# A change to a kernel

A Trainium2 kernel in raw Bass. Each change is traced through the code before it is run; then its result is given, and at the end why.

## The inputs

From the reference program:

~~~python
D_MODEL = 1024
BATCH = 1
SEQ = 512
DEPTH = 1
CONV_DIM = 1024
CONV_WIDTH = 3
DIFF_HEADS = 8
DIFF_HEAD_DIM = 64
DIFF_V_DIM = 2 * DIFF_HEAD_DIM
Q_BLOCK = 128
N_BUCKETS = 32
MAX_DISTANCE = 128
MEM_LEN = 256
CROSS_HEADS = 4
CROSS_HEAD_DIM = D_MODEL // CROSS_HEADS
PEER_HEADS = 8
N_KEYS = 128
N_EXPERTS = N_KEYS * N_KEYS
PEER_TOPK = 16
PEER_DK = 256
PEER_DK_HALF = PEER_DK // 2
PEER_CHUNK = 128
IN_SPLITS = [CONV_DIM, CONV_DIM, CONV_DIM,
             DIFF_HEADS * 2 * DIFF_HEAD_DIM,
             DIFF_HEADS * 2 * DIFF_HEAD_DIM,
             DIFF_HEADS * DIFF_V_DIM,
             D_MODEL, D_MODEL]
IN_COLS = sum(IN_SPLITS)
DEPTH_2 = 2
CHUNK = 64
QBLOCK = 128
HEAD_DIM = 64
HEADS_A = 8
HEADS_B = 8
WIDTH_A = HEADS_A * HEAD_DIM
WIDTH_B = HEADS_B * HEAD_DIM
D_MIX = WIDTH_A + WIDTH_B
IDX_HEADS = 8
IDX_DIM = 64
TOPK_MAX = 256
ALPHA = (2.0 * DEPTH_2) ** 0.25
DN_BETA = (8.0 * DEPTH_2) ** -0.25
LN_EPS = 1e-5
N_IN = int(sum(SPLIT_SIZES))
def setup_inputs(seed=0):
    out = dict(first_inputs(seed))
    for name, value in second_inputs(seed + 1).items():
        if name != "x":
            out[name + "_2"] = value
    return out
def setup_inputs(seed=0):
    import zlib
    import numpy as np
    out = dict(_drawn_inputs(seed))
    spreads = {}
    factors = {'norm_mix_g': 2.723,
     'lambda_q1': 5.779,
     'lambda_k2': 8.0,
     'subln_g': 6.757,
     'norm_cross_g': 8.0,
     'norm_mem_g': 8.0,
     'norm_ffn_g': 8.0,
     'w_pq': 4.505,
     'sub_keys': 4.523,
     'peer_u': 4.987,
     'peer_v': 4.486,
     'final_g': 2.83,
     'rel_bias_2': 8.0}
    for name, (base, spread) in spreads.items():
        noise = np.random.default_rng([zlib.crc32(name.encode()), seed]).standard_normal(out[name].shape)
        drawn = base * np.exp(spread * noise) if base else spread * noise
        out[name] = __import__('jax').numpy.asarray(drawn.astype(out[name].dtype))
    for name, factor in factors.items():
        out[name] = (out[name] * factor).astype(out[name].dtype)
    return out
~~~

## The kernel

This version passes the check below. Parts that the changes do not touch are left out, as marked.

~~~python
import math
from contextlib import ExitStack
import numpy as np
import concourse.bass as bass
from concourse import mybir
P = 128
S = 512
T = S // P
D = 1024
KC = D // P
BANK = 512
MEM = 256
MT = MEM // P
HEADS = 8
DH = 64
# ... lines 16 to 23 left out
PAIRS = HEADS // 2
# ... lines 25 to 29 left out
NEG = -1.0e30
REMOVED = -3.0e38
# ... lines 32 to 41 left out
ROW_W = [P * (j + 1) for j in range(T)]
# ... lines 43 to 46 left out
    def __init__(self, names, sem, of=""):
# ... lines 48 to 61 left out
def product(nc, out, lhsT, rhs, chunks=KC):
    return accumulate(nc, out, [pair for c in range(chunks)
                                for pair in three_passes(lambda part: lhsT(part, c), lambda part: rhs(part, c))])
# ... lines 65 to 79 left out
    def sb(what, shape, dtype=F32):
        return ctx.enter_context(nc.sbuf_tensor(f"{name}_{what}", shape, dtype))
    def banks():
        return ctx.enter_context(nc.psum_tensor(f"{name}_banks", [P, 8, BANK], F32))
    def sem(what):
        own.append(nc.alloc_semaphore(f"{name}_{what}"))
        return own[-1]
# ... lines 87 to 95 left out
    half = N_BUCKETS // 2
# ... lines 97 to 99 left out
def setup_stage(nc, A, m):
    ctx, sb, banks, sem = stage(nc, "setup")
    with ctx:
        ps = banks()
# ... lines 104 to 107 left out
        tri, ones = sb("tri", [P, P]), sb("ones", [P, P])
# ... lines 109 to 116 left out
        half = ROW // 2
        with nc.Block() as block:
            @block.sync
            def _(sp):
# ... lines 121 to 124 left out
                for n, name in enumerate(("lambda_q1", "lambda_k1", "lambda_q2", "lambda_k2")):
                    sp.dma_start(lam_vec[:, n, :], A[name].to_broadcast([P, DH])).then_inc(lam_loaded, 16)
# ... lines 127 to 129 left out
            def _(pool):
# ... lines 131 to 133 left out
                nc.gpsimd.memset(ones[:, :], -1.0).then_inc(filled, 1)
# ... lines 135 to 145 left out
                nc.gpsimd.tensor_copy(m.neg_ones[:, :], ones[:, :])
# ... lines 147 to 178 left out
def norm_stage(nc, name, m, src, tiles, gain, nat, dst_t, ahead=(), first_rows=None):
    split = len(dst_t.shape) == 4
    ctx, sb, banks, sem = stage(nc, name)
    with ctx:
        ps = banks()
        g = sb("gain", [P, D])
        squares = sb("squares", [P, 2, D])
        total, mean, rms, inv = (sb(n, [P, tiles]) for n in ("total", "mean", "rms", "inv"))
        gain_loaded, squared, mean_ready = sem("gain_loaded"), sem("squared"), sem("mean_ready")
        rms_ready, inv_ready, normed, turned = sem("rms_ready"), sem("inv_ready"), sem("normed"), sem("turned")
        high_ready = sem("high_ready")
        ahead_loaded, ahead_high = [sem(f"ahead{n}_loaded") for n in range(len(ahead))], sem("ahead_high")
        def half_tile(part, t, n):
            chunks, tokens = slice(n * KC // 2, (n + 1) * KC // 2), slice(t * P, (t + 1) * P)
            return dst_t[:, part, chunks, tokens] if split else dst_t[:, chunks, tokens]
        def turned_half(t, n):
            return ps[:, 2 * t + n, :].rearrange("p (c q) -> p c q", q=P)
        with nc.Block(no_gpsimd_drain=first_rows is not None) as block:
            @block.sync
            def _(sp):
                sp.dma_start(g[:, :], gain.to_broadcast([P, D])).then_inc(gain_loaded, 16)
# ... lines 200 to 227 left out
            def _(dve):
# ... lines 229 to 231 left out
                nc.vector.reciprocal(inv[:, :], rms[:, :]).then_inc(inv_ready, 1)
                dve.wait_ge(gain_loaded, 16)
                dve.wait_ge(inv_ready, 1)
                for t in range(tiles):
                    nc.vector.scalar_tensor_tensor(out=tile_of(nat, t), in0=src[:, t, :], scalar=inv[:, t:t + 1], in1=g[:, :],
                                                   op0=ALU.mult, op1=ALU.mult).then_inc(normed, 1)
# ... lines 238 to 246 left out
            def _(pe):
                for t in range(tiles):
                    pe.wait_ge(normed, t + 1)
# ... lines 250 to 256 left out
def diff_attention_stage(nc, A, m, h_t, w, parts, heads_out):
    ctx, sb, banks, sem = stage(nc, "diff")
    Q, K, V, O, TURN, LOGIT = 0, 1, 2, 3, (2, 4), (5, 6, 7)
    w_in = chunked(A["w_in"][0])
    with ctx:
        ps = banks()
# ... lines 263 to 266 left out
        neg_top, total, inv = (sb(n, [P, T, 2]) for n in ("neg_top", "total", "inv"))
# ... lines 268 to 274 left out
        with nc.Block() as block:
            @block.sync
            def _(sp):
# ... lines 278 to 287 left out
                def spread(n, heads):
                    source = m.bias_rows[n, heads, :].unsqueeze(1).to_broadcast([heads.stop - heads.start, P, ROW])
                    sp.dma_start((m.table1, m.table2)[n][heads, :, :], source).then_inc(m.tables_spread, 16)
# ... lines 291 to 294 left out
                spread(0, slice(0, 1))
# ... lines 296 to 298 left out
                spread(0, slice(1, HEADS))
                spread(1, slice(0, HEADS))
# ... lines 301 to 310 left out
            def _(pe):
                def project(n, bank, h, first):
# ... lines 313 to 318 left out
                    product(nc, ps[:, bank, :], lambda part, c: parts[n][:, part, c, :], lambda part, c: h_t[:, part, c, :])\
# ... lines 320 to 445 left out
            def _(dve):
                def softmax(h):
                    dve.wait_ge(bias_loaded, 16 * (h + 1))
                    for j in range(T):
                        row = slice(ROW_AT[j], ROW_AT[j] + ROW_W[j])
# ... lines 451 to 457 left out
                def mix(h, first):
                    dve.wait_ge(exp_done, T * (h + 1))
                    nc.vector.reciprocal(inv[:, :, :], total[:, :, :]).then_inc(inv_ready, 1)
                    dve.wait_ge(inv_ready, h + 1)
                    nc.vector.tensor_scalar(inv[:, :, 1], inv[:, :, 1], m.lam[:, 0:1], None, ALU.mult).then_inc(share_ready, 1)
                    dve.wait_ge(share_ready, h + 1)
                    for j in range(T):
                        row = slice(ROW_AT[j], ROW_AT[j] + ROW_W[j])
                        nc.vector.tensor_scalar(prob[:, 1, row], prob[:, 1, row], inv[:, j, 1:2], None, ALU.mult).then_inc(scaled, 1)
                    if not first:
                        dve.wait_ge(turned, T * h)
                    for j in range(T):
                        row = slice(ROW_AT[j], ROW_AT[j] + ROW_W[j])
                        dve.wait_ge(scaled, T * h + j + 1)
                        nc.vector.scalar_tensor_tensor(out=mixed[:, row], in0=prob[:, 0, row], scalar=inv[:, j, 0:1],
# ... lines 473 to 482 left out
def head_norm_stage(nc, A, m, heads_out, attn_t):
    ctx, sb, banks, sem = stage(nc, "headnorm")
    with ctx:
        ps = banks()
        g = sb("gain", [P, 1])
        squares = sb("squares", [P, T, D])
        total, mean, rms, inv = (sb(n, [P, T * HEADS]) for n in ("total", "mean", "rms", "inv"))
        gain_loaded, squared, mean_ready, rms_ready = sem("gain_loaded"), sem("squared"), sem("mean_ready"), sem("rms_ready")
        summed, step, normed, turned, high_ready = sem("summed"), sem("step"), sem("normed"), sem("turned"), sem("high_ready")
        groups = heads_out[:, :, :].rearrange("p t (h e) -> p (t h) e", e=P)
        with nc.Block() as block:
# ... lines 494 to 507 left out
            def _(dve):
# ... lines 509 to 515 left out
                nc.vector.reciprocal(inv[:, :], rms[:, :]).then_inc(step, 1)
                dve.wait_ge(step, 1)
                nc.vector.tensor_scalar(inv[:, :], inv[:, :], 1.0 - LAM_INIT, None, ALU.mult).then_inc(step, 1)
                dve.wait_ge(step, 2)
                for t in range(T):
                    tile = slice(t * HEADS, (t + 1) * HEADS)
                    nc.vector.tensor_tensor(groups[:, tile, :], groups[:, tile, :], inv[:, tile].unsqueeze(2).to_broadcast([P, HEADS, P]), ALU.mult)\
                        .then_inc(normed, 1)
# ... lines 524 to 529 left out
            def _(pe):
                for t in range(T):
                    pe.wait_ge(normed, t + 1)
# ... lines 533 to 536 left out
def conv_stage(nc, A, m, h_t, gate_w, gate_parts, conv_t):
    ctx, sb, banks, sem = stage(nc, "conv")
    WIDTH = 3
    w_in = chunked(A["w_in"][0])
    with ctx:
        ps = banks()
# ... lines 543 to 557 left out
        with nc.Block() as block:
# ... lines 559 to 578 left out
            def _(pe):
                def products(i, first):
                    for n, read in ((C, gate_copied), (X, u_ready), (B, conv_done)):
# ... lines 582 to 585 left out
                        product(nc, ps[:, n, :], lambda part, c: parts[n][:, part, c, :], lambda part, c: h_t[:, part, c, :]).then_inc(s.done[n], 1)
# ... lines 587 to 661 left out
def merge_stage(nc, A, m, h_t, gate_w, gate_parts, conv_t, attn_t, merged_t):
    ctx, sb, banks, sem = stage(nc, "merge")
# ... lines 664 to 667 left out
    with ctx:
        ps = banks()
# ... lines 670 to 679 left out
        with nc.Block() as block:
# ... lines 681 to 699 left out
            def _(pe):
                def products(i, first):
                    for n in range(4):
# ... lines 703 to 709 left out
                        product(nc, ps[:, n, :], lambda part, c: parts[n][:, part, c, :], lambda part, c: sources[n][2][:, part, c, :]).then_inc(s.done[n], 1)
# ... lines 711 to 773 left out
def residual_stage(nc, name, m, src_t, weights, ahead=()):
    ctx, sb, banks, sem = stage(nc, name)
    HALF = D // 2
    view = chunked(weights)
    with ctx:
        ps = banks()
# ... lines 780 to 782 left out
        with nc.Block() as block:
# ... lines 784 to 800 left out
            def _(dve):
                for n in range(2):
                    for t in range(T):
                        dve.wait_ge(done, T * n + t + 1)
                        part = m.x[:, t, n * HALF:(n + 1) * HALF]
                        nc.vector.tensor_tensor(part, part, ps[:, 2 * t + n, :], ALU.add)
# ... lines 807 to 812 left out
def quarters(sb, begun=None):
# ... lines 814 to 822 left out
def load_quarters(sp, s, w, view, begun=None):
# ... lines 824 to 848 left out
def half_products(nc, pe, s, ps, parts, src_t, done, begun=None):
    def chunk_product(n, c, t):
        pairs = three_passes(lambda part: src_t[:, part, c, t * P:(t + 1) * P], lambda part: parts[n, c // (KC // 2)][:, part, c % (KC // 2), :])
# ... lines 852 to 869 left out
def cross_stage(nc, A, m, h_t, mem_t, w, parts, out_t):
    ctx, sb, banks, sem = stage(nc, "cross")
    DC = CROSS_DH // P
    Q, K, LOGIT, V, TURN = (0, 1), 2, (3, 4), 5, (6, 7)
    OUT = (5, 3)
    views = cross_views(A)
    with ctx:
        ps = banks()
        q_t, k_t, v = sb("q_t", [P, DC, S]), sb("k_t", [P, DC, MEM]), sb("v", [P, MT, CROSS_DH])
        prob, prob_t = sb("prob", [P, T, MEM]), sb("prob_t", [P, MT, S])
        neg_top, total, inv = (sb(n, [P, T]) for n in ("neg_top", "total", "inv"))
# ... lines 881 to 884 left out
        with nc.Block() as block:
# ... lines 886 to 899 left out
            def _(pe):
                def project_qk(h, first):
# ... lines 902 to 904 left out
                    for d in range(DC):
                        last = product(nc, ps[:, Q[d], :], lambda part, c: parts["q"][:, part, c, d * P:(d + 1) * P], lambda part, c: h_t[:, part, c, :])
# ... lines 907 to 910 left out
                    for d in range(DC):
                        last = product(nc, ps[:, K, d * MEM:(d + 1) * MEM], lambda part, c: parts["k"][:, part, c, d * P:(d + 1) * P],
                                       lambda part, c: mem_t[:, part, c, :])
# ... lines 914 to 925 left out
                def project_v(h, first=False):
                    if not first:
                        pe.wait_ge(s.split["v"], h)
                    for b in range(MT):
                        last = product(nc, ps[:, V, b * CROSS_DH:(b + 1) * CROSS_DH], lambda part, c: mem_t[:, part, c, b * P:(b + 1) * P],
                                       lambda part, c: parts["v"][:, part, c, :])
# ... lines 932 to 1012 left out
            def _(dve):
                def softmax(h):
# ... lines 1015 to 1019 left out
                    nc.vector.reciprocal(inv[:, :], total[:, :]).then_inc(inv_ready, 1)
                    dve.wait_ge(inv_ready, h + 1)
                    for t in range(T):
                        nc.vector.tensor_scalar(prob[:, t, :], prob[:, t, :], inv[:, t:t + 1], None, ALU.mult).then_inc(scaled, 1)
# ... lines 1024 to 1057 left out
    at = m.experts[:, t, h * TOPK + k:h * TOPK + k + 1]
    nc.gpsimd.indirect_dma_start(row_buffer(m, r), None, A["peer_rows"], bass.IndirectOffsetOnAxis(ap=at, axis=0))\
        .then_inc(m.row_loaded[SLOT_OF[r]], 16)
class Routing:
# ... lines 1062 to 1091 left out
    def choose(self, nc, dve, m, h, t, shifted_used=None, kept=None):
# ... lines 1093 to 1109 left out
        nc.vector.tensor_tensor(self.pairs[:, :, :], top[:, 0, :].unsqueeze(2).to_broadcast(shape),
                                top[:, 1, :].unsqueeze(1).to_broadcast(shape), ALU.add)
# ... lines 1112 to 1124 left out
        nc.vector.tensor_tensor(m.shifted[:, t, :], best[:, :], best[:, 0:1].to_broadcast([P, TOPK]), ALU.subtract).then_inc(self.shifted_ready, 1)
# ... lines 1126 to 1132 left out
        nc.vector.tensor_tensor(hot[:, :, :, :].rearrange("p c k i -> p (c k) i"),
                                digit_id[:, :, :].rearrange("p c k -> p (c k)").unsqueeze(2).to_broadcast(shape),
                                m.iota16[:, :].unsqueeze(1).to_broadcast(shape), ALU.is_equal)
        dve.drain()
        nc.vector.tensor_tensor(hot[:, :, :, :], hot[:, :, :, :], self.top_id[:, :, :].unsqueeze(2).to_broadcast([P, 2, TOPK, TOPK]), ALU.mult)
# ... lines 1138 to 1142 left out
def opening_stage(nc, A, m, cross_t):
    ctx, sb, banks, sem = stage(nc, "opening")
    HALF = D // 2
    NEAR = 2 * P
    view = chunked(A["w_co"][0])
    with ctx:
        ps = banks()
# ... lines 1150 to 1152 left out
        total, mean, rms, inv = (sb(n, [P, 2]) for n in ("total", "mean", "rms", "inv"))
# ... lines 1154 to 1156 left out
        added, squared, mean_ready, rms_ready = sem("added"), sem("squared"), sem("mean_ready"), sem("rms_ready")
        inv_ready, normed, turned, h_ready = sem("inv_ready"), sem("normed"), sem("turned"), sem("h_ready")
# ... lines 1159 to 1163 left out
        with nc.Block() as block:
            @block.sync
            def _(sp):
# ... lines 1167 to 1172 left out
                sp.dma_start(g[:, :], A["norm_ffn_g"].to_broadcast([P, D])).then_inc(gain_loaded, 16)
# ... lines 1174 to 1176 left out
            def _(pool):
                for c in range(KC):
                    for n in range(2):
                        pool.wait_ge(high, 2 * c + n + 1)
                        whole, part = w[n, c // 4], parts[n, c // 4]
                        low_part(nc.gpsimd, part[:, LOW, c % 4, :], whole[:, c % 4, :], part[:, HIGH, c % 4, :]).then_inc(split, 1)
            @block.scalar
            def _(act):
                def squares(t):
                    act.wait_ge(added, t + 1)
# ... lines 1187 to 1215 left out
            def _(dve):
                def add(t):
                    dve.wait_ge(done, t + 1)
                    x = m.x[:, t, :].rearrange("p (a b) -> p a b", a=2)
                    nc.vector.tensor_tensor(x, x, ps[:, 2 * t:2 * t + 2, :], ALU.add).then_inc(added, 1)
# ... lines 1221 to 1223 left out
                def scale(t):
                    dve.wait_ge(rms_ready, t + 1)
                    nc.vector.reciprocal(inv[:, t:t + 1], rms[:, t:t + 1]).then_inc(inv_ready, 1)
# ... lines 1227 to 1229 left out
                    nc.vector.scalar_tensor_tensor(out=nat[:, t, :], in0=m.x[:, t, :], scalar=inv[:, t:t + 1], in1=g[:, :],
                                                   op0=ALU.mult, op1=ALU.mult).then_inc(normed, 1)
# ... lines 1232 to 1241 left out
            def _(pe):
                def add_chunk(t, n, c):
                    pairs = three_passes(lambda part: cross_t[:, part, c, t * P:(t + 1) * P], lambda part: parts[n, c // 4][:, part, c % 4, :])
# ... lines 1245 to 1251 left out
                def turn(t):
                    pe.wait_ge(normed, t + 1)
# ... lines 1254 to 1278 left out
def peer_stage(nc, A, m, h_t, nat):
    ctx, sb, banks, sem = stage(nc, "peer")
# ... lines 1281 to 1284 left out
    NT = len(tiles)
# ... lines 1286 to 1290 left out
    Q, KEYS, SCORES, ACC = (0, 1), 2, (2, 3), (4, 6)
# ... lines 1292 to 1298 left out
    with ctx:
        ps = banks()
# ... lines 1301 to 1304 left out
        total, inv = sb("total", [P, T]), sb("inv", [P, T])
# ... lines 1306 to 1313 left out
        with nc.Block(no_gpsimd_drain=True) as block:
# ... lines 1315 to 1335 left out
            def _(pe):
                def query(h, c):
# ... lines 1338 to 1341 left out
                    made = accumulate(nc, ps[:, Q[c], :], [(w[:, k, c * P:(c + 1) * P], h_t[:, k, :]) for k in range(KC)])
                    if c == 1:
                        made.then_inc(q_done, 1)
# ... lines 1345 to 1427 left out
            def _(dve):
                def softmax(h, n):
                    two = slice(2 * n, 2 * n + 2)
# ... lines 1431 to 1433 left out
                    nc.vector.reciprocal(inv[:, two], total[:, two]).then_inc(norm, 1)
                    dve.wait_ge(norm, 2 * (2 * h + n) + 2)
                    nc.vector.tensor_tensor(m.gates[:, two, h * TOPK:(h + 1) * TOPK], powers[:, two, :],
                                            inv[:, two].unsqueeze(2).to_broadcast([P, 2, TOPK]), ALU.mult).then_inc(gates_ready, 1)
# ... lines 1438 to 1480 left out
                weigh(UNITS * LOTS - 1)
                add_unit(UNITS - 1)
QA, KA, VA, GA, QB, KB, VB, GB, QI = (n * S for n in range(9))
KI = QI + HEADS * DH
# ... lines 1485 to 1490 stand in the diff
        return [(kind, "q", p), (kind, "k", p)]
    def quarters_of(kind, name):
        return [(kind, name, b) for b in range(4)]
    return [("kI",)] + [("qI", n) for n in range(4)] + quarters_of(STICK, "v") + pair(STICK, 0) + quarters_of(STICK, "g") \
# ... lines 1495 to 1498 left out
def weight_block(w_in, w_out, name):
# ... lines 1500 to 1510 left out
    else:
        col = FIRST_COL[name[0]][name[1]]
        block = by_chunk[2 * name[2]:2 * name[2] + 2, :, col:col + HALF]
# ... lines 1514 to 1518 left out
class Layout:
    def __init__(self, tiles):
        first, last = tiles[0], tiles[-1]
        self.stick, at = {}, 0
# ... lines 1523 to 1526 left out
        self.cols = at
        self.row, at = {}, 0
# ... lines 1529 to 1531 left out
        assert at == self.cols <= BANK
# ... lines 1533 to 1541 left out
def layer_points(tiles):
    NT = len(tiles)
# ... lines 1544 to 1562 left out
        whole, so_far, self.at, self.lots, dotted = sum(w for _, w in points), 0, {}, {}, 0
# ... lines 1564 to 1569 left out
def group_stage(nc, A, m, number, out):
    ctx, sb, banks, sem = stage(nc, f"group{number}")
    tiles = GROUPS[number]
    first, last, NT = tiles[0], tiles[-1], len(tiles)
    OLD = first * P
    NQ = NT * P
# ... lines 1576 to 1579 left out
    SC = lay.cols
    bg = Background(next_tiles, tiles)
    WS = 6
    UNITS = 2 * PAIRS
    SCORES = HEADS * len(searched)
    jobs = input_jobs(tiles)
# ... lines 1586 to 1591 stand in the diff
    def local(t):
        return slice((t - first) * P, (t - first + 1) * P)
    def pair_banks(u):
        return 2 + 2 * (u % 2)
    with ctx:
        ps = banks()
# ... lines 1598 to 1604 stand in the diff
        work = sb("work", [P, 3, 2, SC])
        share = sb("share", [P, NT, HALF])
        suffix = sb("suffix", [P, 2, 2 * P]) if NT == 1 else None
        bias = sb("bias", [P, 2, 2, SC])
        score, keep = sb("score", [P, max(len(searched), 1), ROW_W[last]]), sb("keep", [P, SC])
# ... lines 1610 to 1612 left out
        stats, moments = sb("stats", [P, NT, 2, 6]), sb("moments", [P, NT, 2])
        var, log_var, inv = sb("var", [P, NT]), sb("log_var", [P, NT]), sb("inv", [P, NT])
# ... lines 1615 to 1618 left out
        head_w_loaded, affine_loaded, stored = sem("head_w_loaded"), sem("affine_loaded"), sem("stored")
        key_i_loaded, kept, k_kept = sem("key_i_loaded"), sem("kept"), [sem(f"k_kept{n}") for n in range(3)]
        k_loaded, values_loaded = [sem(f"k_loaded{n}") for n in range(3)], [sem(f"values_loaded{n}") for n in range(2)]
        bias_loaded = [sem(f"bias_loaded{n}") for n in range(2)]
        proj_done, proj_copied, out_used, out_done = sem("proj_done"), sem("proj_copied"), sem("out_used"), sem("out_done")
        scored, rectified, summed, keep_ready, bias_ready = sem("scored"), sem("rectified"), sem("summed"), sem("keep_ready"), sem("bias_ready")
# ... lines 1625 to 1630 stand in the diff
        with nc.Block(no_gpsimd_drain=True) as block:
            @block.sync
            def _(sp):
                def load_block(n):
# ... lines 1635 to 1646 left out
                            sp.wait_ge(proj_done, job_at[l, "pair", PAIRS * name[0] + name[2]] + 1)
                        else:
                            sp.wait_ge(proj_done, job_at[l, f"{name[1]}{name[0]}", last] + 1)
                    l, b = divmod(n, BLOCKS)
# ... lines 1651 to 1661 stand in the diff
                    sp.dma_start(values[half][:, 0:first, :], m.value_store[l, half, 0:first].rearrange("t p n -> p t n")).then_inc(values_loaded[half], 16)
                def load_old_key_i(l):
                    if l and SCORES:
                        sp.wait_ge(scored, SCORES * l)
# ... lines 1666 to 1688 left out
                def pairs_of(l, b):
                    for u in range(UNITS):
                        kind, p = divmod(u, PAIRS)
                        if b == WEIGHTS.index((kind, "k", p)):
                            if first and u + 1 < UNITS:
                                load_old_keys(l, u + 1)
                            elif first and l + 1 < LAYERS:
# ... lines 1696 to 1704 stand in the diff
                    load_old_values(0, STICK)
                    load_old_keys(0, 0)
                    load_old_values(0, SPARSE)
                for n in range(2, WS):
# ... lines 1709 to 1739 left out
                sp.wait_ge(normed, 2 * NT * (LAYERS + 1))
# ... lines 1741 to 1748 left out
            def _(pool):
# ... lines 1750 to 1758 left out
                def add_keep(l, p):
# ... lines 1760 to 1762 left out
                    nc.gpsimd.tensor_tensor(bias[:, n % 2, :, :], bias[:, n % 2, :, :], keep[:, :].unsqueeze(1).to_broadcast([P, 2, SC]), ALU.add)\
# ... lines 1764 to 1779 left out
            def _(pe):
# ... lines 1781 to 1784 left out
                    return ps[:, n % 2, :]
                def copied(job):
                    pe.wait_ge(proj_copied, job_at[job] + 1)
                def weights_of(l, *name):
# ... lines 1789 to 1794 stand in the diff
                    bank = start(("x", t, n) if l == 0 else (l - 1, "x", t, n))
                    pe.wait_ge(normed, 2 * NT * l + 2 * (t - first) + n + 1)
                    for c in range(4):
                        made = nc.tensor.transpose(bank[:, c * P:(c + 1) * P], m.x[:, t, n * HALF + c * P:n * HALF + (c + 1) * P], m.ident[:, :])
                    made.then_inc(proj_done, 1)
                def index_keys(l):
                    bank = start((l, "kI"))
                    made = turned_product(bank[:, 0:NQ], weights_of(l, "kI"))
                    if l == 0:
                        pe.wait_ge(head_w_loaded, 16)
                    if searched:
                        for t in tiles:
                            at = NQ + (t - first) * HEADS
                            made = accumulate(nc, bank[:, at:at + HEADS], [(x_t[:, c, local(t)], head_w[:, l, c, :]) for c in range(KC)])
                    made.then_inc(proj_done, 1)
                def index_queries(l, n):
                    bank = start((l, "qI", n))
                    for k in range(2):
                        made = turned_product(bank[:, k * NQ:(k + 1) * NQ], weights_of(l, "qI", 2 * n + k))
                    made.then_inc(proj_done, 1)
# ... lines 1815 to 1826 left out
                def natural(l, name, half):
                    for t in tiles:
                        bank = start((l, f"{name}{half}", t))
                        for b in range(4):
                            w = weights_of(l, half, name, b)
                            for c in range(2):
                                made = nc.tensor.matmul(bank, x_t[:, 2 * b + c, local(t)], w[:, c * HALF:(c + 1) * HALF],
                                                        start=b == 0 and c == 0, stop=b == 3 and c == 1)
                        made.then_inc(proj_done, 1)
                def pair(l, u):
                    bank = start((l, "pair", u))
                    for k, name in enumerate("qk"):
                        made = turned_product(bank[:, k * NQ:(k + 1) * NQ], weights_of(l, u // PAIRS, name, u % PAIRS))
                    made.then_inc(proj_done, 1)
# ... lines 1841 to 1845 left out
                def stick_logits(l, u):
# ... lines 1847 to 1854 left out
                    for i in range(last + 1):
                        t = max(i, first)
                        at, width = lay.stick[i, t], (last - t + 1) * P
                        for e in range(2):
                            rows = slice(e * DH, (e + 1) * DH)
                            nc.tensor.matmul(bank(e)[:, at:at + width], k_t[rows, n % 3, i * P:(i + 1) * P], q_t[rows, n % 2, (t - first) * P:NQ],
                                             start=i == 0, stop=False, skip_group_check=True)
                    for e in range(2):
                        for t in tiles:
                            at = lay.stick[t, t]
                            made = nc.tensor.matmul(bank(e)[:, at:at + P], m.ident[:, :], m.not_before[:, :], start=False, stop=False, skip_group_check=True)
                    made.then_inc(logits_done, 1)
                def tails(l, u):
                    pe.wait_ge(soft_ready, PAIRS * l + u + 1)
                    for e in range(2):
# ... lines 1870 to 1874 left out
                        if NT == 2:
                            made = later(P, soft[:, 2 * P:3 * P])
                        else:
                            later(0, suffix[:, e, 0:(last - 1) * P])
                            made = later((last - 1) * P, soft[:, last * P:(last + 1) * P])
                    made.then_inc(tail_done, 1)
                def stick_out(l, u):
# ... lines 1882 to 1888 left out
                    for t in tiles:
                        for e in range(2):
                            cols = slice((2 * u + e) * DH, (2 * u + e + 1) * DH)
                            made = accumulate(nc, ps[:, O_BANK[STICK, t], cols],
                                              [(work[:, 1, e, lay.stick[i, t]:lay.stick[i, t] + P], values[STICK][:, i, cols]) for i in range(t + 1)])
                    made.then_inc(attended, 1)
                def sparse_logits(l, u):
# ... lines 1896 to 1901 left out
                    for t in tiles:
                        for e in range(2):
                            rows = slice(e * DH, (e + 1) * DH)
                            made = nc.tensor.matmul(ps[:, pair_banks(u) + e, lay.row[t]:lay.row[t] + ROW_W[t]], q_t[rows, n % 2, local(t)],
                                                    k_t[rows, n % 3, 0:ROW_W[t]], start=True, stop=True)
                    made.then_inc(logits_done, 1)
                def turn_weights(l, u):
                    pe.wait_ge(prob_ready, PAIRS * l + u - PAIRS + 1)
                    for e in range(2):
                        for b in range(SC // P):
                            made = nc.tensor.transpose(ps[:, pair_banks(u) + e, b * P:(b + 1) * P], work[:, u % 2, e, b * P:(b + 1) * P], m.ident[:, :])
                    made.then_inc(turned, 1)
                def sparse_out(l, u):
# ... lines 1915 to 1921 left out
                    for t in tiles:
                        for e in range(2):
                            cols = slice((2 * p + e) * DH, (2 * p + e + 1) * DH)
                            at = lay.row[t]
                            made = accumulate(nc, ps[:, O_BANK[SPARSE, t], cols],
                                              [(work[:, 2, e, at + b * P:at + (b + 1) * P], values[SPARSE][:, b, cols]) for b in range(t + 1)])
                    made.then_inc(attended, 1)
                def turn_mix(l, half):
                    for n, t in enumerate(tiles):
                        bank = start((l, f"mix{half}", t))
                        pe.wait_ge(gated, NT * (2 * l + half) + n + 1)
                        for c in range(4):
                            made = nc.tensor.transpose(bank[:, c * P:(c + 1) * P], mix[:, n, half * HALF + c * P:half * HALF + (c + 1) * P], m.ident[:, :])
                        made.then_inc(proj_done, 1)
                def output(l):
                    copied((l, "mix1", last))
                    for c in range(KC):
                        w = weights_of(l, "out", c)
                        for n, t in enumerate(tiles):
                            for half in range(2):
                                made = nc.tensor.matmul(ps[:, 2 + 2 * n + half, :], mix_t[:, c, local(t)], w[:, half * HALF:(half + 1) * HALF],
                                                        start=c == 0, stop=c == KC - 1)
                            if c == KC - 1:
# ... lines 1945 to 1950 stand in the diff
                            turn_input(l, t, n)
                    copied(("x", last, 1) if l == 0 else (l - 1, "x", last, 1))
                    index_keys(l)
                    index_queries(l, 0)
# ... lines 1955 to 1969 left out
                    for u in range(PAIRS, UNITS):
# ... lines 1971 to 1975 left out
                        if u == PAIRS:
                            natural(l, "g", SPARSE)
                        sparse_out(l, u)
                        if u == PAIRS:
# ... lines 1980 to 1985 stand in the diff
                    ready = bg.lots[point]
                    for lot in range(done, ready):
                        act.wait_ge(dotted, bg.LOT * (lot + 1))
                        if lot >= bg.RING:
# ... lines 1990 to 2001 left out
                def inverse_roots(count):
# ... lines 2003 to 2005 left out
                    nc.scalar.activation(inv[:, :], log_var[:, :], ACT.Exp, scale=-0.5).then_inc(inv_ready, 1)
# ... lines 2007 to 2051 left out
                def gates(l, half, done):
# ... lines 2053 to 2056 left out
                    for n, t in enumerate(tiles):
# ... lines 2058 to 2060 left out
                        nc.scalar.activation(mix[:, n, half * HALF:(half + 1) * HALF], bank, ACT.Copy)
# ... lines 2062 to 2067 left out
                def sparse_weights(l, u):
                    n = PAIRS * l + u - PAIRS
                    for e in range(2):
                        for k, t in enumerate(tiles):
# ... lines 2072 to 2074 left out
                            made = nc.scalar.activation(row, row, ACT.Exp, scale=-1.0, bias=neg_top[:, u % 2, e, k:k + 1], accum_out=total[:, k, h:h + 1])
                    made.then_inc(prob_ready, 1)
# ... lines 2077 to 2088 left out
                for n, t in enumerate(tiles):
                    made = nc.scalar.activation(mix[:, n, :], m.x[:, t, :], ACT.Square, accum_out=inv[:, n:n + 1])
                    made.then_inc(squared, 1)
# ... lines 2092 to 2150 left out
            def _(dve):
# ... lines 2152 to 2180 left out
                            add(n - bg.LAG)
                    return max(done, bg.at[point])
                def scale_input():
                    for n in range(NT):
# ... lines 2185 to 2195 stand in the diff
                    t = searched[si]
                    row = score[:, si, 0:ROW_W[t]]
                    head = weight[:, t - first, h:h + 1]
                    dve.wait_ge(rectified, count + 1)
# ... lines 2200 to 2216 left out
                def keep_found():
                    for si, t in enumerate(searched):
                        at = lay.row[t]
                        made = nc.vector.tensor_scalar(keep[:, at:at + ROW_W[t]], score[:, si, 0:ROW_W[t]], REMOVED, NEG, ALU.not_equal, ALU.mult)
                    made.then_inc(keep_ready, 1)
                def soft(l, u):
# ... lines 2223 to 2225 left out
                    made = nc.vector.scalar_tensor_tensor(out=near, in0=ps[:, pair_banks(u):pair_banks(u) + 2, 0:SC], scalar=0.0, in1=near,
                                                          op0=ALU.max, op1=ALU.add)
                    if NT == 1:
                        dve.drain()
                        later = near[:, :, last * P:(last + 1) * P]
                        for i in range(last - 1, 0, -1):
                            into = suffix[:, :, (i - 1) * P:i * P]
                            made = nc.vector.tensor_tensor(into, near[:, :, i * P:(i + 1) * P], later, ALU.add)
# ... lines 2234 to 2236 left out
                    made.then_inc(soft_ready, 1)
                def apply_gates(l, half):
                    for n, t in enumerate(tiles):
                        count = NT * (2 * l + half) + n
                        part = mix[:, n, half * HALF:(half + 1) * HALF]
                        dve.wait_ge(gate_step, 2 * count + 2)
                        nc.vector.tensor_tensor(part, part, share[:, n, :], ALU.mult).then_inc(gate_ready, 1)
                def gated_stick(l):
                    dve.wait_ge(attended, UNITS * l + PAIRS)
                    dve.wait_ge(gate_ready, NT * (2 * l + 1))
                    for n, t in enumerate(tiles):
                        part = mix[:, n, 0:HALF]
                        nc.vector.tensor_tensor(part, part, ps[:, O_BANK[STICK, t], :], ALU.mult).then_inc(gated, 1)
                def shares(l):
# ... lines 2251 to 2253 left out
                    for n in range(NT):
                        part = mix[:, n, HALF:D].rearrange("p (h e) -> p h e", e=DH)
                        nc.vector.tensor_tensor(part, part, inv_total[:, n, :].unsqueeze(2).to_broadcast([P, HEADS, DH]), ALU.mult)
                    dve.drain()
                def gated_sparse(l):
                    dve.wait_ge(attended, UNITS * (l + 1))
                    for n, t in enumerate(tiles):
                        part = mix[:, n, HALF:D]
                        nc.vector.tensor_tensor(part, part, ps[:, O_BANK[SPARSE, t], :], ALU.mult).then_inc(gated, 1)
                def shift(l, u):
# ... lines 2264 to 2274 left out
                    for e in range(2):
                        for k, t in enumerate(tiles):
                            row = slice(lay.row[t], lay.row[t] + ROW_W[t])
# ... lines 2278 to 2280 left out
                def add_output(l):
                    for n, t in enumerate(tiles):
                        dve.wait_ge(out_done, NT * l + n + 1)
                        for half in range(2):
                            part = m.x[:, t, half * HALF:(half + 1) * HALF]
                            nc.vector.scalar_tensor_tensor(out=part, in0=part, scalar=ALPHA, in1=ps[:, 2 + 2 * n + half, :], op0=ALU.mult, op1=ALU.add)\
                                .then_inc(added, 1)
                        for half in range(2):
                            dve.wait_ge(added, 2 * (NT * l + n) + half + 1)
                            nc.vector.bn_stats(stats[:, n, half, :], m.x[:, t, half * HALF:(half + 1) * HALF])
                        dve.drain()
                        nc.vector.bn_aggr(moments[:, n, :], stats[:, n, :, :])
# ... lines 2293 to 2310 stand in the diff
                    nc.vector.memset(keep[0:CHUNK, CHUNK:P], NEG)
                done = rows((0, "first"), done)
                scale_input()
                each = DSA_TOPK // 8 // PAIRS
                for l in range(LAYERS):
# ... lines 2316 to 2373 left out
    def sb(name, shape, dtype=F32):
        return ctx.enter_context(nc.sbuf_tensor(name, shape, dtype))
# ... lines 2376 to 2468 left out
~~~

## The check

Each version is built for the chip and then run in the instruction-level simulator with its race detector on. The run must end, and the outputs must be finite and agree with the reference within bounds. A version can fail by a data race, a semaphore race, a deadlock, NaN or inf, wrong values, a read of memory that it has not written, or a refusal by the build. The simulator fills memory that was never written with NaN and refuses most reads of bytes that still belong to an earlier tile. The race detector takes semaphore waits and drains, with what follows from them, as order. Queue order serves between TensorE's matmuls and transposes, except in the row-tile case below; on another engine it does not order a compute instruction's write after an earlier compute instruction's read, whatever the distance. It also counts as data races, when nothing orders them, two engines on one PSUM bank and 32-partition quadrant, reads included; two matmuls from different row tiles of one tiling mode into one bank and quadrant; and two Pool instructions in which different Q7 cores both read or both write the same 16 partitions, the cores being counted from each operand's start partition. A wait on an engine's compute instruction covers its earlier compute instructions. Most reads of SBUF or PSUM bytes last written under another tensor's name are refused, padding included.

## Change 1, to the kernel above

~~~diff
--- before.py
+++ after.py
@@ -1485,6 +1485,7 @@
 WI = KI + DH
 HALF = D // 2
 STICK, SPARSE = 0, 1
+GAIN_AT, SHIFT_AT, FINAL_AT = 0, 32, 64
 FIRST_COL = {STICK: {"q": QA, "k": KA, "g": GA, "v": VA}, SPARSE: {"q": QB, "k": KB, "g": GB, "v": VB}}
 def weight_order():
     def pair(kind, p):
@@ -1586,6 +1587,7 @@
     for l in range(LAYERS):
         jobs += [(l,) + job for job in layer_jobs(tiles)] + ([(l,) + job for job in input_jobs(tiles)] if l + 1 < LAYERS else [])
     job_at = {job: n for n, job in enumerate(jobs)}
+    GAIN_BANK, SHIFT_BANK = 6, 4 if NT == 1 else 2
     O_BANK = {(half, t): 6 + (n if NT == 2 else half) for half in range(2) for n, t in enumerate(tiles)}
     def block_at(l, *name):
         return l * BLOCKS + WEIGHTS.index(name)
@@ -1598,7 +1600,7 @@
         ring = sb("ring", [P, WS, D])
         head_w = sb("head_w", [P, LAYERS, KC, HEADS])
         x_t, mix_t, mix = sb("x_t", [P, KC, NQ]), sb("mix_t", [P, KC, NQ]), sb("mix", [P, NT, D])
-        affine = sb("affine", [P, 2, D])
+        affine, ones = sb("affine", [FINAL_AT + 1, D]), sb("ones", [FINAL_AT + 1, P])
         key_i, query_i = sb("key_i", [P, (last + 1) * P]), sb("query_i", [P, 4, NQ])
         q_t, k_t = sb("q_t", [P, 2, NQ]), sb("k_t", [P, 3, (last + 1) * P])
         values = [sb(f"values{half}", [P, last + 1, HALF]) for half in range(2)]
@@ -1625,6 +1627,7 @@
         logits_done, soft_step, soft_ready, tail_done, weighted = sem("logits_done"), sem("soft_step"), sem("soft_ready"), sem("tail_done"), sem("weighted")
         shifted, prob_ready, turned, turn_copied, attended = sem("shifted"), sem("prob_ready"), sem("turned"), sem("turn_copied"), sem("attended")
         gate_step, gate_ready, gated = sem("gate_step"), sem("gate_ready"), sem("gated")
+        ones_ready, final_loaded, affine_ready = sem("ones_ready"), sem("final_loaded"), sem("affine_ready")
         added, var_ready, inv_step, inv_ready, scaled, normed = sem("added"), sem("var_ready"), sem("inv_step"), sem("inv_ready"), sem("scaled"), sem("normed")
         squared = sem("squared")
         dotted, gelu_done, weighed = sem("dotted"), sem("gelu_done"), sem("weighed")
@@ -1651,11 +1654,9 @@
                     sp.dma_start(ring[:, n % WS, :], A["weights_2"][l, b]).then_inc(w_loaded[n % WS], 16)
                 def load_affine(l):
                     if l:
-                        sp.wait_ge(normed, 2 * NT * (l + 1))
-                    else:
-                        sp.wait_ge(normed, 2 * NT)
-                    sp.dma_start(affine[:, 0, :], A["ln_g_2"][l:l + 1, :].to_broadcast([P, D])).then_inc(affine_loaded, 16)
-                    sp.dma_start(affine[:, 1, :], A["ln_b_2"][l:l + 1, :].to_broadcast([P, D])).then_inc(affine_loaded, 16)
+                        sp.wait_ge(affine_ready, l + 1)
+                    sp.dma_start(affine[GAIN_AT:GAIN_AT + 1, :], A["ln_g_2"][l:l + 1, :]).then_inc(affine_loaded, 16)
+                    sp.dma_start(affine[SHIFT_AT:SHIFT_AT + 1, :], A["ln_b_2"][l:l + 1, :]).then_inc(affine_loaded, 16)
                 def load_old_values(l, half):
                     if l:
                         sp.wait_ge(attended, UNITS * (l - 1) + PAIRS * (half + 1))
@@ -1696,9 +1697,9 @@
                                 load_old_keys(l + 1, 0)
                             if keeps and u:
                                 store_keys(l, u - 1)
+                sp.dma_start(affine[FINAL_AT:FINAL_AT + 1, :], A["final_g"].unsqueeze(0)).then_inc(final_loaded, 16)
                 for n in range(2):
                     load_block(n)
-                sp.dma_start(affine[:, 0, :], A["final_g"].unsqueeze(0).to_broadcast([P, D])).then_inc(affine_loaded, 16)
                 sp.dma_start(head_w[:, :, :, :], A["head_weights_2"]).then_inc(head_w_loaded, 16)
                 if first:
                     load_old_key_i(0)
@@ -1789,6 +1790,17 @@
                     n = block_at(l, *name)
                     pe.wait_ge(w_loaded[n % WS], 16 * (n // WS + 1))
                     return ring[:, n % WS, :]
+                def spread(at, bank):
+                    for half in range(2):
+                        made = nc.tensor.matmul(ps[:, bank + half, :], ones[at:at + 1, :], affine[at:at + 1, half * HALF:(half + 1) * HALF],
+                                                start=True, stop=True)
+                    return made
+                def spread_affine(l):
+                    pe.wait_ge(affine_loaded, 32 * (l + 1))
+                    spread(GAIN_AT, GAIN_BANK)
+                    if NT == 2:
+                        pe.wait_ge(added, 2 * NT * l + 2)
+                    spread(SHIFT_AT, SHIFT_BANK).then_inc(affine_ready, 1)
                 def turned_product(into, w):
                     return accumulate(nc, into, [(w[:, c * P:(c + 1) * P], x_t[:, c, :]) for c in range(KC)])
                 def turn_input(l, t, n):
@@ -1945,6 +1957,9 @@
                                 made.then_inc(out_done, 1)
                         if c < KC - 1:
                             made.then_inc(out_used, 1)
+                pe.wait_ge(ones_ready, 1)
+                pe.wait_ge(final_loaded, 16)
+                spread(FINAL_AT, GAIN_BANK).then_inc(affine_ready, 1)
                 for l in range(LAYERS):
                     for t in tiles:
                         for n in range(2):
@@ -1980,6 +1995,7 @@
                             turn_mix(l, STICK)
                     turn_mix(l, SPARSE)
                     output(l)
+                    spread_affine(l)
             @block.scalar
             def _(act):
                 def gelus(point, done):
@@ -2185,11 +2201,11 @@
                         dve.wait_ge(squared, n + 1)
                         nc.vector.tensor_scalar(var[:, n:n + 1], inv[:, n:n + 1], 1.0 / D, 1e-6, ALU.mult, ALU.add).then_inc(var_ready, 1)
                     dve.wait_ge(inv_ready, 1)
-                    dve.wait_ge(affine_loaded, 16)
+                    dve.wait_ge(affine_ready, 1)
                     for n, t in enumerate(tiles):
                         for half in range(2):
                             part = m.x[:, t, half * HALF:(half + 1) * HALF]
-                            nc.vector.scalar_tensor_tensor(out=part, in0=part, scalar=inv[:, n:n + 1], in1=affine[:, 0, half * HALF:(half + 1) * HALF],
+                            nc.vector.scalar_tensor_tensor(out=part, in0=part, scalar=inv[:, n:n + 1], in1=ps[:, GAIN_BANK + half, :],
                                                            op0=ALU.mult, op1=ALU.mult).then_inc(normed, 1)
                 def sum_scores(l, n):
                     (si, h), count = divmod(n, HEADS), SCORES * l + n
@@ -2293,18 +2309,19 @@
                         dve.drain()
                         nc.vector.tensor_scalar(var[:, n:n + 1], moments[:, n, 1:2], 1e-5, None, ALU.add).then_inc(var_ready, 1)
                 def normalise(l):
-                    dve.wait_ge(affine_loaded, 16 + 32 * (l + 1))
+                    dve.wait_ge(affine_ready, l + 2)
                     dve.wait_ge(inv_ready, l + 2)
                     for n, t in enumerate(tiles):
                         for half in range(2):
-                            part, cols = m.x[:, t, half * HALF:(half + 1) * HALF], slice(half * HALF, (half + 1) * HALF)
+                            part = m.x[:, t, half * HALF:(half + 1) * HALF]
                             count = 2 * (NT * l + n) + half + 1
-                            nc.vector.scalar_tensor_tensor(out=part, in0=part, scalar=moments[:, n, 0:1], in1=affine[:, 0, cols],
+                            nc.vector.scalar_tensor_tensor(out=part, in0=part, scalar=moments[:, n, 0:1], in1=ps[:, GAIN_BANK + half, :],
                                                            op0=ALU.subtract, op1=ALU.mult).then_inc(scaled, 1)
                             dve.wait_ge(scaled, count)
-                            nc.vector.scalar_tensor_tensor(out=part, in0=part, scalar=inv[:, n:n + 1], in1=affine[:, 1, cols],
+                            nc.vector.scalar_tensor_tensor(out=part, in0=part, scalar=inv[:, n:n + 1], in1=ps[:, SHIFT_BANK + half, :],
                                                            op0=ALU.mult, op1=ALU.add).then_inc(normed, 1)
                 done = 0
+                nc.vector.memset(ones[:, :], 1.0).then_inc(ones_ready, 1)
                 if first == 0:
                     nc.vector.memset(keep[:, 0:P], 0.0)
                     dve.drain()
~~~

### Trace

1. Hunks in order.
- Row constants `GAIN_AT, SHIFT_AT, FINAL_AT = 0, 32, 64`.
- `GAIN_BANK, SHIFT_BANK = 6, 4 if NT == 1 else 2`. Python parses this as 6, and 4 or 2.
- `affine` shrinks from [128, 2, 1024] to [65, 1024], and a new `ones` of [65, 128] appears.
- New semaphores `ones_ready`, `final_loaded`, `affine_ready`.
- `load_affine` loads single rows. Its wait is now `affine_ready` for l=1 and nothing for l=0.
- The `final_g` load goes to row 64 and moves ahead of the weight blocks.
- PE gains `spread` and `spread_affine`, one final spread before the layer loop, and one spread after each `output(l)`.
- DVE `scale_input` and `normalise` read `ps` instead of `affine`, with new waits. DVE also memsets `ones`.

2. Is the new matmul legal? `nc.tensor.matmul(ps[:, bank + half, :], ones[at:at + 1, :], affine[at:at + 1, ...])` has K=1, M=128 and N=512 in fp32. The output is 512 fp32, exactly one 2 KiB bank. Both operands start at the same partition, 0, 32 or 64, which are legal row-tile starts in the Trainium skill's TensorE page. The product is 1.0 times the row on all 128 output partitions, so each partition receives the gain or shift row. Half 0 takes columns 0:512 into `bank`, and half 1 takes 512:1024 into `bank + 1`. The DVE side reads `GAIN_BANK + half` with the same half, so the columns match.

3. Who writes the operand bytes? `nc.vector.memset(ones[:, :], 1.0).then_inc(ones_ready, 1)` covers all 65 rows, and PE waits `ones_ready` 1 before its first spread. `affine` row 64 is written by the DMA on `final_loaded`, and PE waits 16. Rows 0 and 32 come from two DMAs of 16 each, and `pe.wait_ge(affine_loaded, 32 * (l + 1))` needs both. Rows between these are never written, but every read slices one row. No NaN enters.

4. Counting `affine_loaded`: l=0 gives 32, wait 32. For l=1 the DMAs follow `sp.wait_ge(affine_ready, 2)`, so they start only after spread_affine(0), itself after 32. The wait for 64 can then be met only by all four. The former 16 from `final_g` has moved to its own semaphore, and both old DVE waits on `affine_loaded` are replaced.

5. Counting `affine_ready`: final spread 1, spread_affine(0) 2, spread_affine(1) 3. `scale_input` waits 1, and `normalise(l)` waits l+2, so 2 and 3. load_affine(1) waits 2. Does the increment on the SHIFT matmul cover the GAIN matmuls, which use another row tile? The TensorE page states that matmuls end in program order, concurrent tiles included, and the check says a wait on an engine's compute instruction covers its earlier compute instructions. The rewrite of rows 0 and 32 for layer 1 is therefore ordered after both reads.

6. Banks 6 and 7 at the start. The final spread writes them, and DVE reads them in `scale_input`, incrementing `normed` up to 2·NT. The next writers are the layer 0 `stick_out` products through O_BANK, and with NT=1 the `sparse_out` products for bank 7. Before those, PE runs `turn_input(0, t, n)` with `pe.wait_ge(normed, 2 * NT * l + 2 * (t - first) + n + 1)`. Its last value is 2·NT, so all reads of banks 6 and 7 are over. The transposes in between go to banks 0 and 1 only.

7. Banks 6 and 7 after output(l). Their last readers are `gated_stick` and `gated_sparse`. `turn_mix(l, SPARSE)` waits `gated` up to NT·(2l+2), which is every one of those reads, and precedes `output(l)` and the spread on PE. Then `normalise(l)` reads the banks, and `turn_input(l+1)` waits up to 2·NT·(l+2), exactly the count after normalise(l): scale_input gives 2·NT and each layer adds 2·NT. Layer 1's O writes are ordered.

8. SHIFT banks for NT=2 are 2 and 3, into which `output` wrote tile 0 (`2 + 2 * n + half`, n=0). Is DVE done reading? `add_output` increments `added` once per half. For l=0, tile 0 reaches 2, and the wait is 2·2·0+2 = 2. For l=1, four came before, tile 0 reaches 6, and the wait is 6. Meanwhile DVE may read banks 4 and 5 for tile 1, which are other banks. DVE gets to these adds from `out_done`, already issued by PE, so no cycle forms.

9. SHIFT banks for NT=1 are 4 and 5, while output uses 2 and 3 and O uses 6 and 7. The last user is the pair of u=7: `pair_banks(7)` = 4. Its logits are consumed before `prob_ready`, waited in `turn_weights`. Its transposes are copied to `work[:, 2, ...]`, which `sparse_out` reads. The wait heading `sparse_out` is left out. That product cannot read `work` correctly without the copy being complete, and `attended`, then `gated`, then `turn_mix` follow it. The next writers of banks 4 and 5 are layer 1's `index_scores` matmuls, behind the `normed` wait of step 7.

10. Row tiles into one bank. Final (row tile 64) and GAIN (row tile 0) share banks 6 and 7, separated by affine_ready, normed and PE's wait, not by queue order. GAIN and SHIFT of one layer use different banks. The K=64 logits in banks 2 to 5 and the row-tile-32 SHIFT matmuls are separated by the DVE and ACT chains of steps 8 and 9. Every spread has `start=True`, so stale written-bits do not add old data.

11. DVE operands: `in0=part` is SBUF, `in1=ps[...]` is the only PSUM tensor input, the scalar is an SBUF column and the output is SBUF. The one-PSUM-input rule holds. DVE reads banks 6, 7 and SHIFT while PE is at `turn_input`, which writes banks 0 and 1, so there is no shared bank. `m.x` is written in place as earlier, with `scaled` between the two passes.

12. Could SP block? load_affine's call site is left out. For l=0 a wait vanished. For l=1 the condition moved from `normed` 4·NT to `affine_ready` 2, which happens earlier, since normalise(0) itself waits for it. Does PE's new wait after output(l) create a cycle? PE's next work was already waiting for normalise(l), which needed the same loads, and out_done and out_used precede the spread. Anything SP awaited from PE beyond that point was already behind those loads.

13. Early SP order: `final_g` goes before two blocks and has no wait. PE needs it first, then DVE scales. Space falls: 8192 bytes per partition become 4096 + 512. Three more semaphores are allocated; the total is not visible, but the limit is probably not reached.

14. Weighing: no fault was met. The riskiest new access is the SHIFT spread over banks 2 and 3 for NT=2 while DVE adds the output, closed by `pe.wait_ge(added, 2 * NT * l + 2)`. The remaining doubt is in the unseen copy wait for banks 4 and 5 and in the semaphore total. A pass is forecast.

Verdict before the run: it passes the check (chance of passing: 88 in 100).

### Result

The version passed the check. It also gave the right result on a Trainium2 chip.

## Why change 1 passed

A near version failed with a semaphore race:

~~~text
SemaphoreRace: PE (I-10706) waits for semaphore $215 group0_affine_loaded >= 16, which can be met by SP (I-9910) (incremented it to 16) and also by SP (I-9927) (incremented it to 48): on hardware the wait may pass after either.
~~~

From that version to this one:

~~~diff
--- before.py
+++ after.py
@@ -1628,5 +1628,5 @@
         shifted, prob_ready, turned, turn_copied, attended = sem("shifted"), sem("prob_ready"), sem("turned"), sem("turn_copied"), sem("attended")
         gate_step, gate_ready, gated = sem("gate_step"), sem("gate_ready"), sem("gated")
-        ones_ready, affine_ready = sem("ones_ready"), sem("affine_ready")
+        ones_ready, final_loaded, affine_ready = sem("ones_ready"), sem("final_loaded"), sem("affine_ready")
         added, var_ready, inv_step, inv_ready, scaled, normed = sem("added"), sem("var_ready"), sem("inv_step"), sem("inv_ready"), sem("scaled"), sem("normed")
         squared = sem("squared")
@@ -1698,5 +1698,5 @@
                             if keeps and u:
                                 store_keys(l, u - 1)
-                sp.dma_start(affine[FINAL_AT:FINAL_AT + 1, :], A["final_g"].unsqueeze(0)).then_inc(affine_loaded, 16)
+                sp.dma_start(affine[FINAL_AT:FINAL_AT + 1, :], A["final_g"].unsqueeze(0)).then_inc(final_loaded, 16)
                 for n in range(2):
                     load_block(n)
@@ -1797,5 +1797,5 @@
                     return made
                 def spread_affine(l):
-                    pe.wait_ge(affine_loaded, 16 + 32 * (l + 1))
+                    pe.wait_ge(affine_loaded, 32 * (l + 1))
                     spread(GAIN_AT, GAIN_BANK)
                     if NT == 2:
@@ -1959,5 +1959,5 @@
                             made.then_inc(out_used, 1)
                 pe.wait_ge(ones_ready, 1)
-                pe.wait_ge(affine_loaded, 16)
+                pe.wait_ge(final_loaded, 16)
                 spread(FINAL_AT, GAIN_BANK).then_inc(affine_ready, 1)
                 for l in range(LAYERS):
~~~

The easiest place to break is PE's first spread: `spread(FINAL_AT, GAIN_BANK)` must see row 64 of `affine`. In both versions `load_affine(0)` has no wait of its own. Its call is left out of the print, but the message on the near version shows that a second SP increment was not held back until PE had passed that first wait.

In the near version `final_g` and those rows all incremented `affine_loaded`, and PE waited `pe.wait_ge(affine_loaded, 16)`. The message names two SP increments that can meet it, one to 16 and one to 48. The likely pair is the `final_g` load and the second layer-0 row load (16 + 16 + 16 = 48). The DMA page of the Trainium skill says that DMAs complete in no fixed order and that two in flight on one semaphore can mix their counts. A count of 16 then does not prove that row 64 landed.

Here `.then_inc(final_loaded, 16)` and `pe.wait_ge(final_loaded, 16)` belong to one DMA alone. On `affine_loaded`, `32 * (l + 1)` needs both row loads of a layer. Layer 1's loads wait for `affine_ready` 2, which `spread_affine(0)` gives only after its own wait for 32, so they cannot meet that wait. The deciding rule comes from the message and the DMA page.

The trace in hindsight. Steps 3 and 4 decided it: `final_loaded` has one producer, and `affine_loaded` reaches 32, then 64, with layer 1's loads held by `affine_ready` 2. Neither step named the hazard of a shared count, though step 4 noted that the 16 "has moved to its own semaphore".

Recounted: `normed` 2·NT·(l+2), `gated` NT·(2l+2), `added` 2 and 6, `affine_ready` 1, 2, 3, and 8192 against 4608 bytes.

Step 9 rested on the left-out wait heading `sparse_out`, step 12 on the left-out call of `load_affine`, and step 13 on a guess at the semaphore total. The pass in the simulator settles these for the check; the chip run shows a right result.

To carry over. When a load is moved early beside others that no wait holds back, check that every partial count waited for on their semaphore needs all the DMAs that can be in flight on it, save those ordered after the wait or after the increments that it counts; otherwise give the load its own semaphore.
